# Expert weight streaming in the MoE part: ring loads issued in half-chunks, with the matching release and arrival counts

A Trainium2 kernel in raw Bass, reviewed for correctness before it was run.

## The reference

~~~python
import jax
import jax.numpy as jnp
from jax import lax
import numpy as np
D_MODEL = 1024
BATCH = 1
SEQ = 128
DEPTH = 2
DEC_BATCH = 1
DEC_SEQ = 512
PAST_LEN = 128
GRID_W = 64
HEAD_DIM = 64
A_HEADS = 6
A_KV = 2
A_GRP = A_HEADS // A_KV
C_HEADS = 6
C_KV = 2
C_GRP = C_HEADS // C_KV
B_GROUPS = 4
B_GROUP_CH = 64
B_WIDTH = B_GROUPS * B_GROUP_CH
A_Q = A_HEADS * HEAD_DIM
A_KVW = A_KV * HEAD_DIM
C_Q = C_HEADS * HEAD_DIM
C_KVW = C_KV * HEAD_DIM
N_BRANCH = 3
WINDOW = 128
BLOCK = 128
CHUNK = 128
N_EXPERTS = 16
EXPERT_FF = 1024
CAP_FACTOR = 2
ROPE_THETA = 10000.0
ROPE_FREQS = HEAD_DIM // 4
EPS = 1e-6
SPLIT_SIZES = (A_Q, A_KVW, A_KVW, B_WIDTH, B_WIDTH, C_Q, C_KVW, C_KVW, N_BRANCH * D_MODEL)
SPLIT_IDX = tuple(int(i) for i in np.cumsum(SPLIT_SIZES)[:-1])
IN_WIDTH = sum(SPLIT_SIZES)
kernel_name = 'hybrid_diffusion_prefix_step'
def rmsnorm(x, g):
    xf = x.astype(jnp.float32)
    y = xf * lax.rsqrt(jnp.mean(xf * xf, axis=-1, keepdims=True) + EPS)
    return (y * g.astype(jnp.float32)).astype(x.dtype)
def axial_angles(n_tok):
    rows = n_tok // GRID_W
    r = jnp.repeat(jnp.arange(rows, dtype=jnp.float32), GRID_W)
    col = jnp.tile(jnp.arange(GRID_W, dtype=jnp.float32), rows)
    freq = ROPE_THETA ** (-jnp.arange(ROPE_FREQS, dtype=jnp.float32) / ROPE_FREQS)
    return r[:, None] * freq, col[:, None] * freq
def rope_1d(x, ang):
    x1, x2 = x[..., :ROPE_FREQS], x[..., ROPE_FREQS:]
    cos, sin = jnp.cos(ang), jnp.sin(ang)
    return jnp.concatenate([x1 * cos - x2 * sin, x1 * sin + x2 * cos], axis=-1)
def axial_rope(x, ang_r, ang_c):
    shp = (ang_r.shape[0],) + (1,) * (x.ndim - 3) + (ROPE_FREQS,)
    xf = x.astype(jnp.float32)
    half = HEAD_DIM // 2
    out = jnp.concatenate([rope_1d(xf[..., :half], ang_r.reshape(shp)),
                           rope_1d(xf[..., half:], ang_c.reshape(shp))], axis=-1)
    return out.astype(x.dtype)
def softmax_with_sink(s, sink):
    if sink is None:
        return jax.nn.softmax(s, axis=-1)
    sk = sink.astype(jnp.float32)[:, :, None, None]
    m = jnp.maximum(jnp.max(s, axis=-1, keepdims=True), sk)
    e = jnp.exp(s - m)
    return e / (jnp.sum(e, axis=-1, keepdims=True) + jnp.exp(sk - m))
def block_attention(q, k, v, sink):
    b, s, kv, g, hd = q.shape
    nb = s // BLOCK
    qb = jnp.moveaxis(q.reshape(b, nb, BLOCK, kv, g, hd), 1, 0)
    def one_block(qi):
        sc = jnp.einsum('bqkgd,btkd->bkgqt', qi, k).astype(jnp.float32) * (HEAD_DIM ** -0.5)
        p = softmax_with_sink(sc, sink).astype(v.dtype)
        return jnp.einsum('bkgqt,btkd->bqkgd', p, v)
    out = lax.map(one_block, qb)
    return jnp.moveaxis(out, 0, 1).reshape(b, s, kv, g, hd)
def windowed_attention(q, k, v, ck, cv, sink):
    b, s, kv, g, hd = q.shape
    nb = s // BLOCK
    pad = ((0, 0), (BLOCK, BLOCK), (0, 0), (0, 0))
    kp = jnp.pad(k, pad).reshape(b, nb + 2, BLOCK, kv, hd)
    vp = jnp.pad(v, pad).reshape(b, nb + 2, BLOCK, kv, hd)
    kb = jnp.concatenate([kp[:, :-2], kp[:, 1:-1], kp[:, 2:]], axis=2)
    vb = jnp.concatenate([vp[:, :-2], vp[:, 1:-1], vp[:, 2:]], axis=2)
    qb = q.reshape(b, nb, BLOCK, kv, g, hd)
    scale = HEAD_DIM ** -0.5
    s_loc = jnp.einsum('bnqkgd,bnskd->bnkgqs', qb, kb).astype(jnp.float32) * scale
    qi = jnp.arange(BLOCK)[:, None]
    si = jnp.arange(3 * BLOCK)[None, :]
    band = jnp.abs(si - BLOCK - qi) <= WINDOW
    kpos = jnp.arange(nb)[:, None] * BLOCK - BLOCK + jnp.arange(3 * BLOCK)[None, :]
    inside = (kpos >= 0) & (kpos < s)
    mask = band[None] & inside[:, None, :]
    s_loc = jnp.where(mask[None, :, None, None], s_loc, -jnp.inf)
    s_ctx = jnp.einsum('bnqkgd,btkd->bnkgqt', qb, ck).astype(jnp.float32) * scale
    p = softmax_with_sink(jnp.concatenate([s_loc, s_ctx], axis=-1), sink).astype(v.dtype)
    o = (jnp.einsum('bnkgqs,bnskd->bnqkgd', p[..., :3 * BLOCK], vb)
         + jnp.einsum('bnkgqt,btkd->bnqkgd', p[..., 3 * BLOCK:], cv))
    return o.reshape(b, s, kv, g, hd)
def chunk_gmlp(u, v, v_norm_g, w_s, b_s):
    b, n, _ = u.shape
    nc = n // CHUNK
    u = jax.nn.gelu(u).reshape(b, nc, CHUNK, B_GROUPS, B_GROUP_CH)
    v = rmsnorm(jax.nn.gelu(v).reshape(b, nc, CHUNK, B_GROUPS, B_GROUP_CH), v_norm_g.reshape(B_GROUPS, B_GROUP_CH))
    sv = jnp.einsum('gpq,bnqgc->bnpgc', w_s, v) + b_s.T[:, :, None]
    return (u * sv).reshape(b, n, B_WIDTH)
def expert_choice_moe(h, w_router, b_router, w_gate, w_up, w_down):
    b, n, d = h.shape
    cap = CAP_FACTOR * n // N_EXPERTS
    aff = jax.nn.softmax((h @ w_router + b_router).astype(jnp.float32), axis=-1)
    vals, idx = lax.top_k(jnp.swapaxes(aff, 1, 2), cap)
    xg = jax.vmap(lambda xb, ib: xb[ib])(h, idx)
    hh = jax.nn.silu(jnp.einsum('becd,edf->becf', xg, w_gate)) * jnp.einsum('becd,edf->becf', xg, w_up)
    out = jnp.einsum('becf,efd->becd', hh, w_down) * vals[..., None].astype(h.dtype)
    return jax.vmap(lambda ib, ob: jnp.zeros((n, d), ob.dtype).at[ib.reshape(-1)].add(ob.reshape(-1, d)))(idx, out)
def trunk_layer(x, cond, P, l, ctx):
    b, s, _ = x.shape
    mod = (jax.nn.silu(cond) @ P['w_mod'][l] + P['b_mod'][l])[:, None, :]
    sh1, sc1, g1, sh2, sc2, g2 = jnp.split(mod, 6, axis=-1)
    h = rmsnorm(x, P['norm1_g'][l]) * (1 + sc1) + sh1
    aq, ak, av, bu, bv, cq, ck, cv, gl = jnp.split(h @ P['w_in'][l], SPLIT_IDX, axis=-1)
    aq = rmsnorm(aq.reshape(b, s, A_KV, A_GRP, HEAD_DIM), P['a_q_norm'][l])
    ak = rmsnorm(ak.reshape(b, s, A_KV, HEAD_DIM), P['a_k_norm'][l])
    av = av.reshape(b, s, A_KV, HEAD_DIM)
    cq = rmsnorm(cq.reshape(b, s, C_KV, C_GRP, HEAD_DIM), P['c_q_norm'][l])
    ck = rmsnorm(ck.reshape(b, s, C_KV, HEAD_DIM), P['c_k_norm'][l])
    cv = cv.reshape(b, s, C_KV, HEAD_DIM)
    sink = P['a_sink'][l].reshape(A_KV, A_GRP)
    ob = chunk_gmlp(bu, bv, P['b_v_norm'][l], P['b_ws'][l], P['b_bs'][l])
    if ctx is None:
        oa = block_attention(aq, ak, av, sink)
        oc = block_attention(cq, ck, cv, None)
        new = (ak, av, ck, cv)
    else:
        cak, cav, cck, ccv = ctx
        ang_r, ang_c = axial_angles(s)
        oa = windowed_attention(axial_rope(aq, ang_r, ang_c), axial_rope(ak, ang_r, ang_c), av, cak, cav, sink)
        oc = block_attention(axial_rope(cq, ang_r, ang_c),
                             jnp.concatenate([axial_rope(ck, ang_r, ang_c), cck], axis=1),
                             jnp.concatenate([cv, ccv], axis=1), None)
        new = None
    gates = jax.nn.sigmoid(gl.astype(jnp.float32)).astype(x.dtype).reshape(b, s, N_BRANCH, D_MODEL)
    merged = (gates[:, :, 0] * (oa.reshape(b, s, A_Q) @ P['w_a_o'][l])
              + gates[:, :, 1] * (ob @ P['w_b_o'][l])
              + gates[:, :, 2] * (oc.reshape(b, s, C_Q) @ P['w_c_o'][l]))
    x = x + g1 * (merged @ P['w_out'][l])
    h2 = rmsnorm(x, P['norm2_g'][l]) * (1 + sc2) + sh2
    x = x + g2 * expert_choice_moe(h2, P['w_router'][l], P['b_router'][l], P['w_gate'][l], P['w_up'][l], P['w_down'][l])
    return x, new
def setup_inputs(seed: int = 0) -> dict:
    key = jax.random.key(seed)
    ks = iter(jax.random.split(key, 40))
    def nrm(shape, scale=1.0):
        return jax.random.normal(next(ks), shape, jnp.float32) * scale
    def gain(shape):
        return 1.0 + nrm(shape, 0.02)
    D, E, F = D_MODEL, N_EXPERTS, EXPERT_FF
    return {
        'x_prompt': nrm((BATCH, SEQ, D)),
        'x_sample': nrm((DEC_BATCH, DEC_SEQ, D)),
        'cache_a_k': nrm((DEC_BATCH, DEPTH, PAST_LEN, A_KV, HEAD_DIM)),
        'cache_a_v': nrm((DEC_BATCH, DEPTH, PAST_LEN, A_KV, HEAD_DIM)),
        'cache_c_k': nrm((DEC_BATCH, DEPTH, PAST_LEN, C_KV, HEAD_DIM)),
        'cache_c_v': nrm((DEC_BATCH, DEPTH, PAST_LEN, C_KV, HEAD_DIM)),
        'c': nrm((DEC_BATCH, D)),
        'c_ctx': nrm((D,)),
        'norm1_g': gain((DEPTH, D)),
        'w_mod': nrm((DEPTH, D, 6 * D), 0.5 * D ** -0.5),
        'b_mod': nrm((DEPTH, 6 * D), 0.01),
        'w_in': nrm((DEPTH, D, IN_WIDTH), D ** -0.5),
        'a_q_norm': gain((DEPTH, HEAD_DIM)),
        'a_k_norm': gain((DEPTH, HEAD_DIM)),
        'a_sink': nrm((DEPTH, A_HEADS), 0.5),
        'b_v_norm': gain((DEPTH, B_WIDTH)),
        'b_ws': nrm((DEPTH, B_GROUPS, CHUNK, CHUNK), CHUNK ** -0.5),
        'b_bs': gain((DEPTH, B_GROUPS, CHUNK)),
        'c_q_norm': gain((DEPTH, HEAD_DIM)),
        'c_k_norm': gain((DEPTH, HEAD_DIM)),
        'w_a_o': nrm((DEPTH, A_Q, D), A_Q ** -0.5),
        'w_b_o': nrm((DEPTH, B_WIDTH, D), B_WIDTH ** -0.5),
        'w_c_o': nrm((DEPTH, C_Q, D), C_Q ** -0.5),
        'w_out': nrm((DEPTH, D, D), D ** -0.5),
        'norm2_g': gain((DEPTH, D)),
        'w_router': nrm((DEPTH, D, E), D ** -0.5),
        'b_router': nrm((DEPTH, E), 0.01),
        'w_gate': nrm((DEPTH, E, D, F), D ** -0.5),
        'w_up': nrm((DEPTH, E, D, F), D ** -0.5),
        'w_down': nrm((DEPTH, E, F, D), F ** -0.5),
    }
def reference(x_prompt, x_sample, cache_a_k, cache_a_v, cache_c_k, cache_c_v, c, c_ctx,
              norm1_g, w_mod, b_mod, w_in, a_q_norm, a_k_norm, a_sink, b_v_norm, b_ws, b_bs,
              c_q_norm, c_k_norm, w_a_o, w_b_o, w_c_o, w_out, norm2_g, w_router, b_router,
              w_gate, w_up, w_down):
    P = dict(norm1_g=norm1_g, w_mod=w_mod, b_mod=b_mod, w_in=w_in, a_q_norm=a_q_norm, a_k_norm=a_k_norm,
             a_sink=a_sink, b_v_norm=b_v_norm, b_ws=b_ws, b_bs=b_bs, c_q_norm=c_q_norm, c_k_norm=c_k_norm,
             w_a_o=w_a_o, w_b_o=w_b_o, w_c_o=w_c_o, w_out=w_out, norm2_g=norm2_g, w_router=w_router,
             b_router=b_router, w_gate=w_gate, w_up=w_up, w_down=w_down)
    y_prompt = x_prompt
    a_ks, a_vs, c_ks, c_vs = [], [], [], []
    for l in range(DEPTH):
        y_prompt, (ak, av, ck, cv) = trunk_layer(y_prompt, c_ctx[None, :], P, l, None)
        a_ks.append(ak)
        a_vs.append(av)
        c_ks.append(ck)
        c_vs.append(cv)
    y_sample = x_sample
    for l in range(DEPTH):
        y_sample, _ = trunk_layer(y_sample, c, P, l,
                                  (cache_a_k[:, l], cache_a_v[:, l], cache_c_k[:, l], cache_c_v[:, l]))
    new_a_k = jnp.stack(a_ks, axis=1)
    new_a_v = jnp.stack(a_vs, axis=1)
    new_c_k = jnp.stack(c_ks, axis=1)
    new_c_v = jnp.stack(c_vs, axis=1)
    return (y_prompt, y_sample, new_a_k, new_a_v, new_c_k, new_c_v)
_drawn_inputs = setup_inputs
def setup_inputs(seed=0):
    import zlib
    import numpy as np
    out = dict(_drawn_inputs(seed))
    spreads = {}
    factors = {'cache_a_k': 5.161,
     'cache_a_v': 4.39,
     'cache_c_k': 7.808,
     'cache_c_v': 7.114,
     'norm1_g': 2.931,
     'b_mod': 3.751,
     'a_q_norm': 8.0,
     'a_k_norm': 2.729,
     'a_sink': 8.0,
     'b_v_norm': 8.0,
     'b_bs': 8.0,
     'c_q_norm': 8.0,
     'c_k_norm': 2.906,
     'norm2_g': 6.106,
     'b_router': 8.0}
    for name, (base, spread) in spreads.items():
        noise = np.random.default_rng([zlib.crc32(name.encode()), seed]).standard_normal(out[name].shape)
        drawn = base * np.exp(spread * noise) if base else spread * noise
        out[name] = jnp.asarray(drawn.astype(out[name].dtype))
    for name, factor in factors.items():
        out[name] = (out[name] * factor).astype(out[name].dtype)
    return out
~~~

## The kernel before

This version passed the check below.

Parts that the change does not touch are left out, as marked.

~~~python
from contextlib import ExitStack
import concourse.bass as bass
from concourse import mybir
D = 1024
KB = D // 128
NS = 4
NT = NS + 1
DEPTH = 2
HD = 64
QKV = 1792
AQ, AK, AV, BU, BV, CQ, CK, CV = 0, 384, 512, 640, 896, 1152, 1536, 1664
MOD1, MOD2 = 4, 8
MODS = MOD1 + MOD2
QU = QKV // 256
GU = 3 * D // 256
WU = D // 256
E = 16
PAIRS = E // 2
CS, CP = 64, 16
CE = CS + CP
UB = 4
UNITS_E = 2 * 6 * E
AHEAD = 3
FFC = 6
RING = 3
STAGES = (1, 0, 2)
BRANCH = ((0, 1, 2), (6, 7), (3, 4, 5))
MIXER = [(("qkv", 0), 1), (("qkv", 1), 2),
         (("mod", 0), 0), (("mod", 1), 0), (("mod", 2), 0), (("qkv", 2), 1), (("mod", 3), 0), (("mod", 4), 0),
         (("mod", 5), 0), (("qkv", 3), 2), (("mod", 6), 0), (("mod", 7), 0),
         (("gate", 0), 1), (("o", 0), 0), (("gate", 1), 2), (("gate", 2), 1), (("gate", 3), 2), (("o", 1), 0),
         (("gate", 4), 1), (("gate", 5), 2), (("o", 2), 0), (("wo", 0), 1), (("wo", 1), 2)]
NEXT = [(("next", 0), 0), (("next", 1), 1), (("next", 2), 2), (("next", 3), 0)]
PRE = [([(("first", c), c) for c in range(3)] if l == 0 else []) + MIXER + (NEXT if l + 1 < DEPTH else [])
       for l in range(DEPTH)]
SLOT = [dict(p) for p in PRE]
TURN = [{c: sum(s == SLOT[l][c] for _, s in p[:i]) for i, (c, _) in enumerate(p)} for l, p in enumerate(PRE)]
BEFORE = [{c: next((d for d, s in p[:i][::-1] if s == SLOT[l][c]), None) for i, (c, _) in enumerate(p)}
          for l, p in enumerate(PRE)]
PRE_N = [[sum(s == b for _, s in p) for b in range(RING)] for p in PRE]
LOADED = [[sum(PRE_N[k][b] for k in range(l)) + l * (E * FFC // RING) for b in range(RING)] for l in range(DEPTH)]
LAST_PRE = [[[c for c, s in p if s == b][-1] for b in range(RING)] for p in PRE]
U_GATE = QU
U_WO = U_GATE + GU
UA = U_WO + WU
def unit_chunk(u):
    if u < U_GATE:
        return ("qkv", u // 2), u % 2
    if u < U_WO:
        return ("gate", (u - U_GATE) // 2), (u - U_GATE) % 2
    return ("wo", (u - U_WO) // 2), (u - U_WO) % 2
QG = QU * NT
QP = (QG + 1) // 2
QBANK = (0, 1, 6)
def qkv_group(g):
    u, i = divmod(g, NT)
    return u, i if u % 2 == 0 else NT - 1 - i
def qkv_half(g):
    if g ^ 1 >= QG:
        return 0
    (u, t), (v, s) = qkv_group(g), qkv_group(g ^ 1)
    return int((t, u) > (s, v))
SPLIT_AT = {-(-5 * u // 2): u + 1 for u in range(U_GATE - 1)}
SPLIT_AT[15] = U_GATE
MOD_AT = {3 + 4 * i: i for i in range(MOD2)}
FOLD_AT = {5 + 4 * i: i for i in range(MOD2)}
KA_AT = {25 + 2 * t: t for t in range(NT)}
def wo_group(w, t):
    return w * NT + t if w < 2 else 2 * NT + 2 * t + w - 2
H_M = 2 * NT
H_2 = 4 * NT
HQ = 6 * NT
NP = 2 * 3 * NT
UNITS = 2 * NP
GROUPS_G = GU * NT
EPS = 1e-6
SCALE = HD ** -0.5
def pair(j):
    n, g = divmod(j, 3)
    br, t = divmod(n, NT)
    if t == NS:
        blocks = [NS]
    elif br == 0:
        blocks = [b for b in (t - 1, t, t + 1) if 0 <= b < NS] + [NT]
    else:
        blocks = list(range(NS)) + [NT]
    return t, br, g, blocks
FILL = [[[], [], []] for _ in range(NP + 1)]
def put(j, gap, kind, i):
    FILL[j][gap].append((kind, i))
put(0, 0, "gate", 0)
put(0, 0, "gate", 1)
put(0, 0, "gate", 2)
for n, (j, gap) in enumerate([(j, gap) for j in (1, 2, 3) for gap in (0, 2)] + [(j, 0) for j in range(4, 15)]):
    put(j, gap, "gate", 3 + n)
for t in range(NT):
    put(2 + t, 0, "kc", t)
    put(4 + t, 1, "mlp", t)
    put(5 + t, 1, "mix", t)
for n, (j, gap) in enumerate([(6, 2), (7, 2), (8, 2), (9, 2)] + [(j, gap) for j in range(10, 15) for gap in range(3)] +
                             [(15, 0)]):
    put(j, gap, "proj", n)
LAGGED = lambda s: [x for o in range(20) for x in ([("gate", 20 * s + o)] + ([("proj", 20 * s + o - 1)] if o else []))] + \
    [("proj", 20 * s + 19)]
for n, (kind, i) in enumerate(LAGGED(1)):
    put(15 + (n + 1) // 3, (n + 1) % 3, kind, i)
TAIL = LAGGED(2)
put(NP, 0, *TAIL.pop(0))
put(NP, 1, *TAIL.pop(0))
SIDE_ORDER = [("ws", 0), ("ck", 0)] + [("ka", t) for t in range(NT)] + \
    [x for step in FILL for gap in step for x in gap if x[0] != "gate"] + [x for x in TAIL if x[0] != "gate"]
SIDE = {x: i for i, x in enumerate(SIDE_ORDER)}
NSIDE = len(SIDE_ORDER)
def build(nc, A, outs, scratch):
    f32 = mybir.dt.float32
    u32 = mybir.dt.uint32
    ALU = mybir.AluOpType
    ACT = mybir.ActivationFunctionType
    AX = mybir.AxisListType
    y_all, new_a_k, new_a_v, new_c_k, new_c_v = outs
    xs_d, xn_d, g_d = scratch
    x_out = [xs_d] * (DEPTH - 1) + [y_all]
    ctx = ExitStack()
    with ctx:
        def sb(name, shape, dt=f32):
            return ctx.enter_context(nc.sbuf_tensor(name, shape, dt))
        def sem(name):
            return ctx.enter_context(nc.semaphore(name))
        f32r = mybir.dt.float32r
        with ExitStack() as place:
            ringL = place.enter_context(nc.sbuf_tensor("ringL", [128, RING, KB, 512], f32r))
        ring = sb("ring", [128, RING, KB, 512])
        with ExitStack() as place:
            HTL = place.enter_context(nc.sbuf_tensor("HTL", [128, NT, KB, 128], f32r))
        X = sb("X", [128, NT * D])
        EP = sb("EP", [128, 4 * 640])
# ... lines 137 to 162 left out
        fold = sb("fold", [128, 32])
        mcol1 = sb("mcol1", [128, DEPTH, 3 * KB])
        modraw = sb("modraw", [128, 4 * KB])
        modcol = sb("modcol", [128, 2, KB, 2])
# ... lines 167 to 187 left out
        with ExitStack() as first:
            def sa(name, shape, dt=f32, scope=first):
                return scope.enter_context(nc.sbuf_tensor(name, shape, dt))
            with ExitStack() as rounded:
                HTH = sa("HTH", [128, NT, KB, 128], f32r, rounded)
            HT = sa("HT", [128, NT, KB, 128])
            WH = sa("WH", [128, 2, KB, 256], f32r)
            Y = sa("Y", [128, NT * QKV])
            SC = sa("SC", [128, 4096])
            QK = sa("QK", [128, 8 * 640 + 2 * 768])
        with ExitStack() as second:
            def sm_(name, shape, dt=f32):
                return second.enter_context(nc.sbuf_tensor(name, shape, dt))
# ... lines 201 to 210 left out
        U = SC[:, 1536:4096]
# ... lines 212 to 232 left out
        ps = ctx.enter_context(nc.psum_tensor("ps", [128, 8, 512], f32))
        psf = ps.rearrange("p b n -> p (b n)")
        turned_at = lambda v: 1536 + (512 * (v % 2) if pair(v // 2)[1] == 0 else 0)
        s_pair = psf[:, 0:1792].rearrange("p (k c) -> p k c", k=2)
        ring_ready = [sem(f"ring_ready{s}") for s in range(RING)]
        x_in = [sem(f"x_in{t}") for t in range(NT)]
        rope_in = sem("rope_in")
# ... lines 240 to 242 left out
        PARS = 7
# ... lines 244 to 277 left out
        side_done = sem("side_done")
        side_free = sem("side_free")
        hq_done = sem("hq_done")
        hq_free = [sem(f"hq_free{b}") for b in range(2)]
        ss_ready = sem("ss_ready")
        ms_ready = sem("ms_ready")
        sd_ready = sem("sd_ready")
        ROOTS = 2 * NT + 2
        xn_ready = sem("xn_ready")
        modcol_ready = sem("modcol_ready")
        ht_hi = sem("ht_hi")
        ht_lo = sem("ht_lo")
        mt_hi = sem("mt_hi")
        wa_hi = sem("wa_hi")
        wa_lo = sem("wa_lo")
        gelu_ready = sem("gelu_ready")
        sq_ready = sem("sq_ready")
        sq_used = sem("sq_used")
        rs_ready = sem("rs_ready")
        gained = sem("gained")
        qk_ready = sem("qk_ready")
        vg_ready = sem("vg_ready")
        v_ready = sem("v_ready")
        s_done = sem("s_done")
        bank_shared = sem("bank_shared")
        nm_ready = sem("nm_ready")
        e_ready = sem("e_ready")
        es_ready = sem("es_ready")
        pt_done = sem("pt_done")
        pt_evac = [sem(f"pt_evac{b}") for b in range(2)]
        p_ready = sem("p_ready")
        raw_ready = sem("raw_ready")
        pv_done = sem("pv_done")
        o_evac = sem("o_evac")
        merged_ready = sem("merged_ready")
        x_ready = sem("x_ready")
        rt_done = sem("rt_done")
        lg_ready = sem("lg_ready")
        pe_ready = sem("pe_ready")
        aff_ready = sem("aff_ready")
        afft_done = sem("afft_done")
        slots_ready = sem("slots_ready")
        slott_done = sem("slott_done")
        idx_ready = sem("idx_ready")
        moe_init = sem("moe_init")
        xg_ready = [sem(f"xg_ready{b}") for b in range(2)]
        xt_done = sem("xt_done")
        mq_done = sem("mq_done")
        mq_hi = sem("mq_hi")
        mq_free = [sem(f"mq_free{b}") for b in range(2)]
        hi_ready = sem("hi_ready")
        lo_ready = sem("lo_ready")
        unit_used = sem("unit_used")
        sil_ready = sem("sil_ready")
        hh_ready = sem("hh_ready")
        out_evac = [sem(f"out_evac{b}") for b in range(2)]
        mb_ready = sem("mb_ready")
        eo_saved = sem("eo_saved")
        dve_step = sem("dve_step")
        pool_step = sem("pool_step")
        waited = [sem(f"waited_{e}") for e in ("dve", "pe", "pool", "act")]
        def settle(engine, i):
            engine.sem_inc(waited[i], 1)
        def expert_src(l, c, e):
            w = (A["w_gate"], A["w_up"], A["w_gate"], A["w_up"], A["w_down"], A["w_down"])[c]
            n = (0, 0, 1, 1, 0, 1)[c]
            return w[l, e].rearrange("(k p) n -> p k n", p=128)[:, :, 512 * n:512 * n + 512]
        def chunk_src(l, c):
            kind, i = c
            k0, k1 = 0, KB
            if kind == "first":
                w, lo, n = A["w_mod"], 512 * i, 512
            elif kind == "next":
                l, w, lo, n = l + 1, A["w_mod"], 512 * i, 512
            elif kind == "mod":
                w, lo, n = A["w_mod"], 512 * (MOD1 + i), 512
            elif kind == "qkv":
                w, lo = A["w_in"], 512 * i
                n = min(512, QKV - lo)
            elif kind == "gate":
                w, lo, n = A["w_in"], QKV + D * STAGES[i // 2] + 512 * (i % 2), 512
            elif kind == "o":
                br = STAGES[i]
                w, lo, n, k0, k1 = A["w_o"], 0, D, BRANCH[br][0], BRANCH[br][-1] + 1
            else:
                w, lo, n = A["w_out"], 512 * i, 512
            return w[l].rearrange("(k p) n -> p k n", p=128)[:, k0:k1, lo:lo + n]
        def slot_as(l, c, k, n, buf=ring):
            return buf[:, SLOT[l][c]].rearrange("p k n -> p (k n)")[:, 0:k * n].rearrange("p (k n) -> p k n", k=k)
        def unit_cols(l, u, buf):
            c, h = unit_chunk(u)
            return slot_as(l, c, KB, chunk_src(l, c).shape[2], buf)[:, :, 256 * h:256 * h + 256]
        def arrived(engine, l, c):
            engine.wait_ge(ring_ready[SLOT[l][c]], 16 * (LOADED[l][SLOT[l][c]] + TURN[l][c] + 1))
        def qkv_out(copy, p):
            g = 2 * p
            (u, t), b = qkv_group(g), QBANK[p % 3]
            if g + 1 == QG:
                return copy(y[:, t, 256 * u:256 * u + 256], ps[:, b, 0:256])
            v, s = qkv_group(g + 1)
            if u == v:
                t = min(t, s)
                return copy(y[:, t:t + 2, 256 * u:256 * u + 256], ps[:, b].rearrange("p (t n) -> p t n", t=2))
            return copy(y[:, t, 256 * u:256 * u + 512], ps[:, b])
        def evacuated(engine, l, p):
            for b in range(3):
                n = len(range(b, p + 1, 3))
                if n:
                    engine.wait_ge(g_free[b], l * (QP // 3) + n + 1)
        def raw_of(j, b, first, s):
            if first and b == 0:
                return (s // 2) % RING, (s // 2) // RING
            m = 6 * b - 2 + s // 2
            return m % RING, 4 * j + m // RING
        block = ctx.enter_context(nc.Block())
        @block.sync
        def _(sp):
            sp.dma_start(condrow[0:KB], A["c"][0].rearrange("(k p) -> k p", p=128)).then_inc(cond_in, 16)
            sp.dma_start(condrow[KB:2 * KB], A["c_ctx"].rearrange("(k p) -> k p", p=128)).then_inc(cond_in, 16)
            for l in range(DEPTH):
                def released(c):
                    kind, i = c
                    if kind == "first":
                        sp.wait_ge(m_done, i + 1)
                    elif kind == "next":
                        sp.wait_ge(m_done, (l + 1) * MODS + i + 1)
                    elif kind == "mod":
                        sp.wait_ge(m_done, l * MODS + MOD1 + i + 1)
                    elif kind == "qkv":
                        sp.wait_ge(g_done, l * QG + min(2 * NT * (i + 1), QG))
                    elif kind == "gate":
                        sp.wait_ge(gt_done, l * GROUPS_G + 2 * NT * (i + 1))
                    elif kind == "o":
                        sp.wait_ge(side_done, l * NSIDE + SIDE["proj", 20 * i + 19] + 1)
                    else:
                        sp.wait_ge(wo_done, l * (WU * NT) + 2 * NT * (i + 1))
                for c, slot in PRE[l]:
                    if BEFORE[l][c] is not None:
                        released(BEFORE[l][c])
                    elif l:
                        sp.wait_ge(lo_ready, l * UNITS_E + 1 - 2 * (RING - 1 - slot))
                    if c == ("mod", 0):
                        sp.wait_ge(x_in[NT - 1], 16 * (l + 1))
                    src = chunk_src(l, c)
                    sp.dma_start(slot_as(l, c, src.shape[1], src.shape[2]), src).then_inc(ring_ready[slot], 16)
                    if c == ("first", 2):
                        sp.dma_start(HT_chunk, chunk_src(l, ("first", 3))).then_inc(first3_in, 16)
                def expert_chunk(m, slot, e, c):
                    sp.wait_ge(lo_ready, l * UNITS_E + 2 * m - 3)
                    sp.dma_start(ring[:, slot], expert_src(l, c, e)).then_inc(ring_ready[slot], 16)
                for c in range(4):
                    if c < RING:
                        released(LAST_PRE[l][c])
                        sp.dma_start(ring[:, c], expert_src(l, c, 0)).then_inc(ring_ready[c], 16)
                    else:
                        expert_chunk(c, c % RING, 0, c)
                with sp.Fori(1, E) as e:
                    for c in range(FFC):
                        expert_chunk(6 * e - 2 + c, (c + 1) % RING, e if c < 4 else e - 1, c)
                for c in (4, 5):
                    expert_chunk(6 * E - 6 + c, (c + 6 * E - 6) % RING, E - 1, c)
        @block.gpsimd
        def _(pool):
            pool.memset(ident[:, :], 0.0).then_inc(pool_step, 1)
            pool.memset(mask[:, :, :], 0.0).then_inc(pool_step, 1)
            pool.wait_ge(pool_step, 2)
            pool.affine_select(out=ident[:, :], in_=ident[:, :], compare_op=ALU.not_equal, fill=1.0, base=0,
                               pattern=[[-1, 128]], channel_multiplier=1).then_inc(const_ready, 1)
            pool.affine_select(out=mask[:, 0], in_=mask[:, 0], compare_op=ALU.is_ge, fill=-1.0e30, base=0,
                               pattern=[[1, 128]], channel_multiplier=-1).then_inc(const_ready, 1)
            pool.affine_select(out=mask[:, 1], in_=mask[:, 1], compare_op=ALU.is_ge, fill=-1.0e30, base=0,
                               pattern=[[-1, 128]], channel_multiplier=1).then_inc(const_ready, 1)
            pool.sem_inc(xt_done, 2)
            pool.dma_start(mcol1[:, :, :], A["mod1_cols"]).then_inc(mcol1_in, 16)
            for l in range(DEPTH):
                def par(dst, src):
                    pool.dma_start(dst, src).then_inc(par_ready, 16)
                def raw(dst, src):
                    pool.dma_start(dst, src).then_inc(raw_ready, 16)
                def load_params(l):
                    par(gain.rearrange("p a b d -> p (a b d)"), A["qk_gain"][bass.ds(l, 1)].to_broadcast([128, 4 * HD]))
                    par(vgain[:, :], A["b_v_norm"][bass.ds(l, 1)].to_broadcast([128, 256]))
                    par(sink[:, :], A["a_sink"][bass.ds(l, 1)].to_broadcast([128, 6]))
                    par(brt[:, :], A["b_router"][bass.ds(l, 1)].to_broadcast([128, E]))
                    par(bs[:, :], A["b_bs"][l])
                    par(cacheV[:, :, :], A["cache_v"][l])
                    par(wr[:, :, :], A["w_router"][l].rearrange("(k p) n -> p k n", p=128))
                raw(wsraw, A["b_ws"][l].rearrange("g p q -> p g q"))
                raw(ckraw, A["cache_k"][l])
                if l == 0:
                    load_params(0)
                def load_bias(i):
                    pool.dma_start(brow[:, i % 2], A["b_mod"][bass.ds(l, 1), 2 * D + 512 * i:2 * D + 512 * i + 512]
                                   .to_broadcast([2, 512])).then_inc(bias_in[i % 2], 16)
                def store_row(i):
                    pool.wait_ge(mrow_ready, l * MOD2 + i + 1)
                    settle(pool, 2)
                    a = (0, 2, 3, 1)[i // 2]
                    pool.dma_start(g_d[:, a, 512 * (i % 2):512 * (i % 2) + 512], brow[:, i % 2]).then_inc(g_saved, 16)
                    if i + 2 < MOD2:
                        pool.wait_ge(g_saved, 16 * (l * MOD2 + i + 1))
                        settle(pool, 2)
                        load_bias(i + 2)
                def gain_qk(br, t):
                    base = (AQ, CQ)[br]
                    if t == 0:
                        pool.wait_ge(sq_ready, l * 3 + (1, 3)[br])
                    for i, (lo, n) in enumerate(((0, 6), (384, 2))):
                        yh = y[:, t, base + lo:base + lo + 64 * n].rearrange("p (h d) -> p h d", h=n)
                        pool.tensor_tensor(yh, yh, gain[:, br, i:i + 1].to_broadcast([128, n, HD]), ALU.mult
                                           ).then_inc(gained, 1)
                def save_kv(br):
                    pool.wait_ge(qk_ready, l * 2 * NT + NT * (br + 1))
                    settle(pool, 2)
                    for dst, c in (((new_a_k, AK), (new_a_v, AV)), ((new_c_k, CK), (new_c_v, CV)))[br]:
                        pool.dma_start(dst[0, l].rearrange("s k d -> s (k d)"), y[:, NS, c:c + 128]
                                       ).then_inc(kv_saved[br], 16)
# ... lines 495 to 557 left out
                for u in range(AHEAD):
                    pool.wait_ge(hi_ready, l * UNITS_E + u + 1)
                    slot = raw_of(0, 0, True, u)[0]
                    pool.tensor_tensor(w_lo[:, u % UB], ring[:, slot, 4 * (u % 2):4 * (u % 2) + 4],
                                       w_hi[:, u % UB].bitcast(f32), ALU.subtract).then_inc(lo_ready, 1)
                for u in range(AHEAD):
                    pool.wait_ge(lo_ready, l * UNITS_E + u + 2)
                pool.wait_ge(idx_ready, l + 1)
                settle(pool, 2)
# ... lines 567 to 580 left out
                for e in range(3):
                    gather(e)
                if l + 1 < DEPTH:
                    load_params(l + 1)
                for e in range(E):
# ... lines 586 to 590 left out
        def _(pe):
# ... lines 592 to 596 left out
            def transposes(bank, srcs, done):
                for i, s in enumerate(srcs):
                    last = nc.tensor.transpose(ps[:, bank, 128 * i:128 * i + 128], s, ident[:, :])
                last.then_inc(done, 1)
            for l in range(DEPTH):
                def side(kind, i):
                    pe.wait_ge(side_free, l * NSIDE + SIDE[kind, i] + 1)
# ... lines 604 to 611 left out
                def first_group(at, c):
# ... lines 613 to 615 left out
                    else:
                        name = ("first" if at == 0 else "next", c)
                        k = max(at - 1, 0)
                        arrived(pe, k, name)
                        mod_group(at * MODS + c, ring[:, SLOT[k][name]])
                def first_row(at, c):
                    pe.wait_ge(part1_ready, at * MOD1 + c + 1)
# ... lines 623 to 639 left out
                def group(dst, u, t):
                    pe.wait_ge(wa_lo, l * UA + u + 1)
                    wl = unit_cols(l, u, ringL)
                    for k in range(KB):
                        for i, (a, w) in enumerate(((HTH, WH[:, u % 2, k]), (HTH, wl[:, k]), (HTL, WH[:, u % 2, k]))):
                            last = nc.tensor.matmul(dst, a[:, t, k], w, start=k == 0 and i == 0,
                                                    stop=k == KB - 1 and i == 2)
                    return last
                def turn_tile(first, t, srcs):
                    for h in range(2):
# ... lines 650 to 672 left out
                for g in range(QG):
# ... lines 674 to 692 left out
                    if g in MOD_AT:
                        i = MOD_AT[g]
                        arrived(pe, l, ("mod", i))
                        mod_group(l * MODS + MOD1 + i, ring[:, SLOT[l]["mod", i]])
                    if g in FOLD_AT:
                        fold_rows(FOLD_AT[g])
# ... lines 699 to 829 left out
                def route(t):
                    for h in range(2):
                        pe.wait_ge(hq_free[h], l * (HQ // 2) + 2 * NT + t + 2)
                    for k in range(KB):
                        last = nc.tensor.matmul(ps[:, 6, E * t:E * t + E], HT[:, t, k], wr[:, k],
                                                start=k == 0, stop=k == KB - 1)
                    return last
                def out_group(w, t):
                    g = wo_group(w, t)
# ... lines 839 to 848 left out
                for t in range(NT):
                    for w in (2, 3):
                        out_group(w, t)
                    if t >= 2:
                        h2_tile(t - 2)
                        if t >= 3:
                            route(t - 3)
                ahead = l + 1 < DEPTH
                if ahead:
                    first_group(l + 1, 0)
# ... lines 859 to 897 left out
                def chunk(n, u0, lhs, bank):
                    for half in range(2):
                        pe.wait_ge(lo_ready, l * UNITS_E + n + (half + 2))
                        for k in range(4):
                            kb, u = 4 * half + k, u0 + half
# ... lines 903 to 946 left out
                for h in range(2):
                    pe.wait_ge(out_evac[h], l * E + E - 1)
                    chunk(UNITS_E - 4 + 2 * h, 2 * h, hT, 6 + h)
        @block.scalar
        def _(act):
# ... lines 952 to 958 left out
            for l in range(DEPTH):
# ... lines 960 to 977 left out
                def split(u):
# ... lines 979 to 984 left out
                    elif u >= 2:
                        act.wait_ge(g_done, l * QG + NT * (u - 1))
                    nc.scalar.activation(WH[:, u % 2], unit_cols(l, u, ring), ACT.Copy).then_inc(wa_hi, 1)
                def first_part(at, c):
                    act.wait_ge(m_done, at * MODS + c + 1)
# ... lines 990 to 1105 left out
                        if o >= 4 * NT + 2:
                            act.wait_ge(merged_ready, l * 8 * NT + o - 4 * NT - 1)
                        dst = gate_s[:, o % 2]
                    nc.scalar.activation(dst, ps[:, 6, 0:256], ACT.Tanh, scale=0.5).then_inc(gs_ready, 1)
                def mixed_out(t):
                    act.wait_ge(side_done, l * NSIDE + SIDE["mix", t] + 1)
                    nc.scalar.activation(qoT[:, 6:8, 128 * t:128 * t + 128],
                                         ps[:, 7, 0:256].rearrange("p (s n) -> p s n", s=2), ACT.Copy).then_inc(side_free, 1)
                def extra(kind, i):
                    if kind == "gate":
                        gate(i)
                    elif kind == "mix":
                        mixed_out(i)
                    elif kind == "kc":
                        qk_out(1, i)
                for j in range(NP + 1):
                    for kind, i in FILL[j][0]:
                        extra(kind, i)
                    if j < NP:
                        exps(j, 0)
                    for kind, i in FILL[j][1]:
                        extra(kind, i)
                    if j:
                        turned(j - 1)
                    if j < NP:
                        exps(j, 1)
                    for kind, i in FILL[j][2]:
                        extra(kind, i)
                def merged_out(t):
                    for h in range(2):
                        act.wait_ge(hq_done, l * HQ + H_M + 2 * t + h + 1)
                        nc.scalar.activation(HTH[:, t, 4 * h:4 * h + 4], ps[:, 2 + h].rearrange("p (s n) -> p s n", s=4),
                                             ACT.Copy, scale=0.5).then_inc(mt_hi, 1)
                for kind, i in TAIL:
                    extra(kind, i)
                    if kind == "proj" and i > GROUPS_G - NT:
                        merged_out(i - GROUPS_G + NT - 1)
                merged_out(NT - 1)
                def h2_out(t):
                    act.wait_ge(hq_done, l * HQ + H_2 + 2 * t + 1)
                    nc.scalar.activation(HT[:, t, 0:4], ps[:, 2].rearrange("p (s n) -> p s n", s=4),
                                         ACT.Copy).then_inc(hq_free[0], 1)
                for w in range(1, WU):
                    split(U_WO + w)
                for t in range(NT):
                    act.wait_ge(x_ready, l * WU * NT + wo_group(WU - 1, t) + 1)
                    square(1, t)
                    root(NT + 2 + t, rs5[:, t:t + 1], st5[:, t:t + 1])
                    if t >= 2:
                        h2_out(t - 2)
                if l + 1 < DEPTH:
                    first_part(l + 1, 0)
                h2_out(NT - 2)
                h2_out(NT - 1)
                act.wait_ge(lg_ready, l + 1)
                nc.scalar.activation(aff, aff, ACT.Exp).then_inc(pe_ready, 1)
                if l + 1 < DEPTH:
                    first_row(l + 1, 0)
                    for c in range(1, MOD1):
                        first_part(l + 1, c)
                        first_row(l + 1, c)
                    first_cols(l + 1)
                def hi(n, u, raw):
                    act.wait_ge(ring_ready[raw[0]], 16 * LOADED[l][raw[0]] + 16 * (raw[1] + PRE_N[l][raw[0]] + 1))
                    act.wait_ge(unit_used, l * UNITS_E + (n + 1))
                    nc.scalar.activation(w_hi[:, u % UB], ring[:, raw[0], 4 * (u % 2):4 * (u % 2) + 4],
                                         ACT.Copy).then_inc(hi_ready, 1)
                def used(n):
                    act.wait_ge(unit_used, l * UNITS_E + (n + 1 + UB))
                def parts(dst, n):
                    for h in range(2):
                        act.wait_ge(mq_done, l * 64 + (n + h + 1))
                        nc.scalar.activation(dst[:, 0, 4 * h:4 * h + 4], ps[:, 4 + h, 0:4 * CE].rearrange("p (k n) -> p k n", k=4),
                                             ACT.Copy).then_inc(mq_hi, 1)
                def step(j, b, first, last_pair):
                    e = 2 * j + b
                    start = b == 0 and first
                    n = 0 if start else 12 * e - 4
                    for s in range(8 if start else 12):
                        hi(n + s + AHEAD, s + AHEAD, raw_of(j, b, first, s + AHEAD))
                        if s == 1 and not start:
                            parts(hT, 4 * e)
                        if s in (2, 6):
                            used(n + s - 1)
                            nc.scalar.activation(sil[0:CE, s // 4], ps[0:CE, s // 4], ACT.Silu).then_inc(sil_ready, 1)
                        if s == (7 if start else 8) and not (b and last_pair):
                            parts(xT, 4 * e + 2)
                act.wait_ge(moe_init, l * 2 + 2)
                for s in range(2):
                    act.dma_start(g2bc[64 * s:64 * s + 64], g_d[s, 1:2, :].to_broadcast([64, D])).then_inc(g2_ready, 16)
                for u in range(AHEAD):
                    hi(u, u, raw_of(0, 0, True, u))
                parts(xT, 0)
                act.wait_ge(idx_ready, l + 1)
                step(0, 0, True, False)
                step(0, 1, True, False)
                with act.Fori(1, PAIRS - 1) as j:
                    step(j, 0, False, False)
                    step(j, 1, False, False)
                step(PAIRS - 1, 0, False, True)
                step(PAIRS - 1, 1, False, True)
                parts(hT, 62)
                hi(UNITS_E - 1, 3, raw_of(PAIRS - 1, 1, False, 15))
        @block.vector
        def _(dve):
            for s in (g_free[0], g_free[1], g_free[2], wo_free[0], wo_free[1], side_free, hq_free[0], hq_free[1],
                      mq_free[0], mq_free[1], lo_ready, ss_ready):
                dve.sem_inc(s, 1)
            dve.wait_ge(const_ready, 3)
            dve.wait_ge(cond_done, 1)
            nc.vector.memset(condT[:, :, :], 0.0).then_inc(fold_ready, 1)
            dve.wait_ge(fold_ready, 1)
            nc.vector.tensor_copy(condT[:, :, 0:2], ps[:, 7, 0:16].rearrange("p (s k) -> p k s", s=2)).then_inc(cond_ready, 1)
            nc.vector.tensor_reduce(fold[:, :], ident.rearrange("p (j s) -> p s j", j=4), axis=AX.X, op=ALU.add
                                    ).then_inc(fold_ready, 1)
            nc.vector.tensor_copy(identr[:, :], ident[:, :])
            nc.vector.tensor_copy(maskr[:, :, :], mask[:, :, :]).then_inc(round_ready, 1)
            steps = [0]
            TT, TS, STT = nc.vector.tensor_tensor, nc.vector.tensor_scalar, nc.vector.scalar_tensor_tensor
            for l in range(DEPTH):
                def link(ins):
                    steps[0] += 1
                    ins.then_inc(dve_step, 1)
                    dve.wait_ge(dve_step, steps[0])
                def mark(ins):
                    steps[0] += 1
                    ins.then_inc(dve_step, 1)
# ... lines 1233 to 1250 left out
                def split(u):
                    dve.wait_ge(wa_hi, l * UA + u + 1)
                    TT(unit_cols(l, u, ringL), unit_cols(l, u, ring), WH[:, u % 2].bitcast(f32), ALU.subtract
                       ).then_inc(wa_lo, 1)
                def mean(i, t):
# ... lines 1256 to 1523 left out
                dve.wait_ge(idx_ready, l + 1)
                def lo(n, u, raw):
                    dve.wait_ge(hi_ready, l * UNITS_E + (n + 1))
                    TT(w_lo[:, u % UB], ring[:, raw[0], 4 * (u % 2):4 * (u % 2) + 4], w_hi[:, u % UB].bitcast(f32),
                       ALU.subtract).then_inc(lo_ready, 1)
                def parts(dst, n):
                    for h in range(2):
# ... lines 1531 to 1533 left out
                def weighted(e, b, h, n, first=False):
                    dve.wait_ge(unit_used, l * UNITS_E + (n + 1 + UB))
                    if h == 0 and not first:
                        dve.wait_ge(eo_saved, l * (16 * E) + (16 * e - 16))
# ... lines 1538 to 1540 left out
                def step(j, b, first, last_pair):
# ... lines 1542 to 1544 left out
                    for s in range(8 if start else 12):
                        if s in (4, 8) or (s == 7 and start):
                            h = 0 if s == 4 else 1
                            dve.wait_ge(sil_ready, l * 32 + (2 * e + h + 1))
                            dve.wait_ge(unit_used, l * UNITS_E + (n + 4 * h + 4 + UB))
                            TT(hh[0:CE, 512 * h:512 * h + 512], sil[0:CE, h], ps[0:CE, 2 + h], ALU.mult).then_inc(hh_ready, 1)
                        if s == 1 and not (first and b < 2):
# ... lines 1552 to 1568 left out
                step(PAIRS - 1, 1, False, True)
                weighted(E - 2, 0, 1, UNITS_E - 5)
                parts(hT, 62)
                lo(UNITS_E - 1, 3, raw_of(PAIRS - 1, 1, False, 15))
                weighted(E - 1, 1, 0, UNITS_E - 3)
                weighted(E - 1, 1, 1, UNITS_E - 1)
def kernel(**inputs):
    import numpy as np
    import concourse.bacc as bacc
    from concourse.bass_utils import run_bass_kernel_spmd as run
    a = {k: np.asarray(v) for k, v in inputs.items()}
    by_pair = lambda w: w.reshape(DEPTH, 2, 3, HD, D).transpose(0, 2, 1, 3, 4).reshape(DEPTH, 6 * HD, D)
    a["w_o"] = np.concatenate([by_pair(a.pop("w_a_o")), by_pair(a.pop("w_c_o")), a.pop("w_b_o")], axis=1)
    a["qk_gain"] = np.concatenate([a.pop("a_q_norm"), a.pop("a_k_norm"), a.pop("c_q_norm"), a.pop("c_k_norm")], axis=1)
    flat = lambda v: v[0].reshape(DEPTH, 128, 128)
    a["cache_k"] = np.stack([flat(a.pop("cache_a_k")), flat(a.pop("cache_c_k"))], axis=2)
    a["cache_v"] = np.stack([flat(a.pop("cache_a_v")), flat(a.pop("cache_c_v"))], axis=2)
# ... lines 1586 to 1595 left out
    a["rope"] = table.reshape(128, 2, NT, HD)
    cols = lambda v: v.reshape(DEPTH, -1, 128).transpose(2, 0, 1)
    a["mod1_cols"] = np.concatenate([cols(a["b_mod"][:, 0:2 * D]), cols(a.pop("norm1_g"))], axis=2)
    nc = bacc.Bacc("TRN2", target_bir_lowering=False, num_devices=1)
    f32 = mybir.dt.float32
    arrays, aps = {}, {}
    for k, v in a.items():
        arrays[f"in_{k}"] = np.ascontiguousarray(v)
        aps[k] = nc.dram_tensor(f"in_{k}", v.shape, f32, kind="ExternalInput").ap()
    shapes = [(640, D)] + [(1, DEPTH, 128, 2, HD)] * 4
    outs = [nc.dram_tensor(f"out_{i}", s, f32, kind="ExternalOutput").ap() for i, s in enumerate(shapes)]
    scratch = [nc.dram_tensor(n, s, f32, kind="Internal").ap()
# ... lines 1608 to 1610 left out
    y = r.results[0]["out_0"]
    return (y[None, 512:640], y[None, 0:512]) + tuple(r.results[0][f"out_{i}"] for i in range(1, len(shapes)))
~~~

## The change

Each expert weight chunk of `[128, 8, 512]` is now fetched as two DMAs of four k-blocks each, which matches the unit that `hi` and `lo` consume. A half can be reloaded as soon as its own unit has been split, which for half 0 is one unit earlier than before. The first unit of a chunk can also start when its half has landed, without waiting for the whole chunk. `LOADED` and the wait in `hi` are rescaled to two increments of 16 per expert chunk.

~~~diff
--- before.py
+++ after.py
@@ -37,9 +37,9 @@
 TURN = [{c: sum(s == SLOT[l][c] for _, s in p[:i]) for i, (c, _) in enumerate(p)} for l, p in enumerate(PRE)]
 BEFORE = [{c: next((d for d, s in p[:i][::-1] if s == SLOT[l][c]), None) for i, (c, _) in enumerate(p)}
           for l, p in enumerate(PRE)]
 PRE_N = [[sum(s == b for _, s in p) for b in range(RING)] for p in PRE]
-LOADED = [[sum(PRE_N[k][b] for k in range(l)) + l * (E * FFC // RING) for b in range(RING)] for l in range(DEPTH)]
+LOADED = [[sum(PRE_N[k][b] for k in range(l)) + l * (2 * E * FFC // RING) for b in range(RING)] for l in range(DEPTH)]
 LAST_PRE = [[[c for c, s in p if s == b][-1] for b in range(RING)] for p in PRE]
 U_GATE = QU
 U_WO = U_GATE + GU
 UA = U_WO + WU
@@ -337,12 +337,12 @@
         pool_step = sem("pool_step")
         waited = [sem(f"waited_{e}") for e in ("dve", "pe", "pool", "act")]
         def settle(engine, i):
             engine.sem_inc(waited[i], 1)
-        def expert_src(l, c, e):
+        def expert_src(l, c, e, h):
             w = (A["w_gate"], A["w_up"], A["w_gate"], A["w_up"], A["w_down"], A["w_down"])[c]
             n = (0, 0, 1, 1, 0, 1)[c]
-            return w[l, e].rearrange("(k p) n -> p k n", p=128)[:, :, 512 * n:512 * n + 512]
+            return w[l, e].rearrange("(k p) n -> p k n", p=128)[:, 4 * h:4 * h + 4, 512 * n:512 * n + 512]
         def chunk_src(l, c):
             kind, i = c
             k0, k1 = 0, KB
             if kind == "first":
@@ -422,14 +422,18 @@
                     sp.dma_start(slot_as(l, c, src.shape[1], src.shape[2]), src).then_inc(ring_ready[slot], 16)
                     if c == ("first", 2):
                         sp.dma_start(HT_chunk, chunk_src(l, ("first", 3))).then_inc(first3_in, 16)
                 def expert_chunk(m, slot, e, c):
-                    sp.wait_ge(lo_ready, l * UNITS_E + 2 * m - 3)
-                    sp.dma_start(ring[:, slot], expert_src(l, c, e)).then_inc(ring_ready[slot], 16)
+                    for h in range(2):
+                        sp.wait_ge(lo_ready, l * UNITS_E + 2 * m - 4 + h)
+                        expert_half(slot, e, c, h)
+                def expert_half(slot, e, c, h):
+                    sp.dma_start(ring[:, slot, 4 * h:4 * h + 4], expert_src(l, c, e, h)).then_inc(ring_ready[slot], 16)
                 for c in range(4):
                     if c < RING:
                         released(LAST_PRE[l][c])
-                        sp.dma_start(ring[:, c], expert_src(l, c, 0)).then_inc(ring_ready[c], 16)
+                        for h in range(2):
+                            expert_half(c, 0, c, h)
                     else:
                         expert_chunk(c, c % RING, 0, c)
                 with sp.Fori(1, E) as e:
                     for c in range(FFC):
@@ -1165,9 +1169,9 @@
                         first_part(l + 1, c)
                         first_row(l + 1, c)
                     first_cols(l + 1)
                 def hi(n, u, raw):
-                    act.wait_ge(ring_ready[raw[0]], 16 * LOADED[l][raw[0]] + 16 * (raw[1] + PRE_N[l][raw[0]] + 1))
+                    act.wait_ge(ring_ready[raw[0]], 16 * LOADED[l][raw[0]] + 16 * (raw[1] * 2 + PRE_N[l][raw[0]] + u % 2 + 1))
                     act.wait_ge(unit_used, l * UNITS_E + (n + 1))
                     nc.scalar.activation(w_hi[:, u % UB], ring[:, raw[0], 4 * (u % 2):4 * (u % 2) + 4],
                                          ACT.Copy).then_inc(hi_ready, 1)
                 def used(n):
~~~

## The check

The check is the build for the chip, then a run in the instruction-level simulator with its race detector on. The run must end, and the outputs must be finite and agree with the reference within bounds. The ways it can end:

A. it passes
B. a data race: two accesses to the same memory (SBUF, PSUM or DRAM) that nothing orders, a PSUM bank conflict among them
C. a semaphore race: a wait that different increments can meet, or an increment or clear that is not ordered with a wait and can change what the wait sees
D. deadlock or hang: instructions wait on each other for ever, whether the build finds the cycle, the simulator stops, or the run times out
E. NaN or inf turns up in an output or on the way
F. wrong values: finite, but they differ from the reference by more than the check allows
G. a read of memory that was never written or still holds another tile's data, or an access out of bounds
H. the build refuses the kernel: no space, an operand or instruction that the hardware rules do not allow, or a check of the builder such as low-precision accumulation
I. the chip stops the program with an error

## The review, before the run

**Release of the ring (WAR).** Chunk m takes the slot of chunk m-3, whose units are 2m-6 and 2m-5. `lo_ready` starts at 1 (`dve.sem_inc`), so unit 2m-6+h is finished when `lo_ready` reaches `l * UNITS_E + 2 * m - 4 + h`, which is the new wait. For m=3 this gives 2 and 3, so units 0 and 1 are done. `lo` runs after `hi` of the same unit, so both readers of the half have finished. Safe.

**Totals.** There are 96 expert chunks over 3 slots, so 32 chunks and 64 increments per slot per layer. `2 * E * FFC // RING` is 64. `PRE_N` is [14, 8, 8] for layer 0, so `LOADED[1]` is [78, 72, 72], and `arrived` uses the same table. The last unit has slot 2, turn 31 and u=3, so `hi` waits for 31·2 + 8 + 1 + 1 = 72 increments. That is exactly what was issued. Safe.

**Parity.** `n` is 0 or `12 * e - 4`, always even, so `u % 2` is the parity of the unit and picks the half that is read. Safe.

**Shapes.** `ring[:, slot, 4 * h:4 * h + 4]` and the `expert_src` slice are both `[128, 4, 512]`, and together the halves cover the old chunk. `raw[1] * 2` is ordinary arithmetic on the loop value. Safe.

**Deadlock.** Half h of chunk m waits only for units of chunk m-3, whose halves were issued earlier on the same queue. The release for the next layer, `l * UNITS_E + 1 - 2 * (RING - 1 - slot)`, counts units and does not change. No cycle.

**Arrival (RAW) through `ring_ready[slot]`.** This deserves the least trust. Before the change, one chunk was in flight per slot semaphore, because the next load of a slot waited for both units of the old one. Now several DMAs increment one semaphore with no wait that orders their completions.

The first case is the prologue. `for h in range(2): expert_half(c, 0, c, h)` issues both halves back to back. In layer 0, slot 0, the semaphore stands at 16·14 = 224. `hi` for unit 0 waits for 16·(0 + 14 + 0 + 1) = 240. The increment of half 0 can take 224 to 240, but so can the increment of half 1. Nothing makes half 0 land first.

The Trainium skill's page "DMA: Bandwidth & Descriptors" says that completion is not FIFO per issuing engine. It also says that two in-flight DMAs sharing a semaphore can meet a wait with a mixture of their engines' increments. Issue order on `sp` therefore does not repair this.

The second case is steady state. Half 1 of chunk m is held only by `lo` of unit 2m-5, an old occupant, so half 0 of chunk m may still be in flight.

The third case crosses chunks. Half 0 of chunk m+3 waits for `lo_ready` 2m+2, which means unit 2m is done. That unit needed only half 0 of chunk m, so half 1 of chunk m may still be outstanding. The wait in `hi` for unit 2m+1 could then be met by the next chunk's increment, and the unit would read stale bytes.

Elsewhere the kernel separates overlapping transfers that it waits for one by one: `ring_ready` per slot, `x_in` per tile, `bias_in[i % 2]`, and `first3_in` beside the ring load. The new code lacks that separation per half. With a `ring_ready` per slot and half, each semaphore would have one load in flight.

**DVE and Pool readers.** They read the ring only after `hi_ready`, so they inherit the weakness of the wait in `hi` and add none.

**PSUM, numerics, initialisation.** PSUM banks, matmul flags and the hi/lo arithmetic are untouched. Every ring byte is still written before use if the waits mean what they intend.

A simulator that completes these DMAs in issue order would give correct values. The detector should nevertheless object to a wait at a partial count while both increments are outstanding.

Chances: A 0.16, B 0.06, C 0.72, D 0.02, E 0.005, F 0.015, G 0.005, H 0.01, I 0.005.

Forecast: C

## The result

The version failed with a semaphore race.

~~~text
SemaphoreRace: Activation (I-14057) waits for semaphore $100 ring_ready0 >= 240, which can be met by SP (I-114) (incremented it to 240) and also by SP (I-115) (incremented it to 256): on hardware the wait may pass after either.
~~~

## The repair

A later version passed the same check. Against the failing version:

~~~diff
--- before.py
+++ after.py
@@ -32,19 +32,19 @@
          (("gate", 4), 1), (("gate", 5), 2), (("o", 2), 0), (("wo", 0), 1), (("wo", 1), 2)]
 NEXT = [(("next", 0), 0), (("next", 1), 1), (("next", 2), 2), (("next", 3), 0)]
 PRE = [([(("first", c), c) for c in range(3)] if l == 0 else []) + MIXER + (NEXT if l + 1 < DEPTH else [])
        for l in range(DEPTH)]
 SLOT = [dict(p) for p in PRE]
 TURN = [{c: sum(s == SLOT[l][c] for _, s in p[:i]) for i, (c, _) in enumerate(p)} for l, p in enumerate(PRE)]
 BEFORE = [{c: next((d for d, s in p[:i][::-1] if s == SLOT[l][c]), None) for i, (c, _) in enumerate(p)}
           for l, p in enumerate(PRE)]
 PRE_N = [[sum(s == b for _, s in p) for b in range(RING)] for p in PRE]
-LOADED = [[sum(PRE_N[k][b] for k in range(l)) + l * (2 * E * FFC // RING) for b in range(RING)] for l in range(DEPTH)]
+LOADED = [[sum(PRE_N[k][b] for k in range(l)) for b in range(RING)] for l in range(DEPTH)]
 LAST_PRE = [[[c for c, s in p if s == b][-1] for b in range(RING)] for p in PRE]
 U_GATE = QU
 U_WO = U_GATE + GU
 UA = U_WO + WU
 def unit_chunk(u):
     if u < U_GATE:
         return ("qkv", u // 2), u % 2
     if u < U_WO:
         return ("gate", (u - U_GATE) // 2), (u - U_GATE) % 2
@@ -229,18 +229,19 @@
         ckraw = QK[:, 2 * D + 512:2 * D + 768].rearrange("p (b q) -> p b q", b=2)
         junk1 = QK[:, 3 * D:4 * D]
         modbc = QK[:, 2 * D:6 * D].rearrange("p (a s d) -> p a s d", a=2, s=2)
         condrow = EP[0:16, 1024:1152]
         ps = ctx.enter_context(nc.psum_tensor("ps", [128, 8, 512], f32))
         psf = ps.rearrange("p b n -> p (b n)")
         turned_at = lambda v: 1536 + (512 * (v % 2) if pair(v // 2)[1] == 0 else 0)
         s_pair = psf[:, 0:1792].rearrange("p (k c) -> p k c", k=2)
         ring_ready = [sem(f"ring_ready{s}") for s in range(RING)]
+        half_ready = [[sem(f"half_ready{s}{h}") for h in range(2)] for s in range(RING)]
         x_in = [sem(f"x_in{t}") for t in range(NT)]
         rope_in = sem("rope_in")
         cond_in = sem("cond_in")
         const_ready = sem("const_ready")
         par_ready = sem("par_ready")
         PARS = 7
         mcol1_in = sem("mcol1_in")
         first3_in = sem("first3_in")
         part1_ready = sem("part1_ready")
@@ -421,19 +422,19 @@
                     src = chunk_src(l, c)
                     sp.dma_start(slot_as(l, c, src.shape[1], src.shape[2]), src).then_inc(ring_ready[slot], 16)
                     if c == ("first", 2):
                         sp.dma_start(HT_chunk, chunk_src(l, ("first", 3))).then_inc(first3_in, 16)
                 def expert_chunk(m, slot, e, c):
                     for h in range(2):
                         sp.wait_ge(lo_ready, l * UNITS_E + 2 * m - 4 + h)
                         expert_half(slot, e, c, h)
                 def expert_half(slot, e, c, h):
-                    sp.dma_start(ring[:, slot, 4 * h:4 * h + 4], expert_src(l, c, e, h)).then_inc(ring_ready[slot], 16)
+                    sp.dma_start(ring[:, slot, 4 * h:4 * h + 4], expert_src(l, c, e, h)).then_inc(half_ready[slot][h], 16)
                 for c in range(4):
                     if c < RING:
                         released(LAST_PRE[l][c])
                         for h in range(2):
                             expert_half(c, 0, c, h)
                     else:
                         expert_chunk(c, c % RING, 0, c)
                 with sp.Fori(1, E) as e:
                     for c in range(FFC):
@@ -1164,19 +1165,19 @@
                 act.wait_ge(lg_ready, l + 1)
                 nc.scalar.activation(aff, aff, ACT.Exp).then_inc(pe_ready, 1)
                 if l + 1 < DEPTH:
                     first_row(l + 1, 0)
                     for c in range(1, MOD1):
                         first_part(l + 1, c)
                         first_row(l + 1, c)
                     first_cols(l + 1)
                 def hi(n, u, raw):
-                    act.wait_ge(ring_ready[raw[0]], 16 * LOADED[l][raw[0]] + 16 * (raw[1] * 2 + PRE_N[l][raw[0]] + u % 2 + 1))
+                    act.wait_ge(half_ready[raw[0]][u % 2], 16 * l * (E * FFC // RING) + 16 * (raw[1] + 1))
                     act.wait_ge(unit_used, l * UNITS_E + (n + 1))
                     nc.scalar.activation(w_hi[:, u % UB], ring[:, raw[0], 4 * (u % 2):4 * (u % 2) + 4],
                                          ACT.Copy).then_inc(hi_ready, 1)
                 def used(n):
                     act.wait_ge(unit_used, l * UNITS_E + (n + 1 + UB))
                 def parts(dst, n):
                     for h in range(2):
                         act.wait_ge(mq_done, l * 64 + (n + h + 1))
                         nc.scalar.activation(dst[:, 0, 4 * h:4 * h + 4], ps[:, 4 + h, 0:4 * CE].rearrange("p (k n) -> p k n", k=4),
~~~

## Which parts matter

Each of these was run through the same check:

- only the part of the repair at lines 41 to 41 (from `LOADED = [[sum(PRE_N[k][b] for k in range(l)) + l * (2 * E * FFC // RI`) of the failing version: failed with a semaphore race, as before
- only the part of the repair at lines 238 to 238 (from `x_in = [sem(f"x_in{t}") for t in range(NT)]`) of the failing version: failed with a semaphore race, as before
- the repair without its part at lines 41 to 41 (from `LOADED = [[sum(PRE_N[k][b] for k in range(l)) + l * (2 * E * FFC // RI`) of the failing version: deadlocked ("DeadlockException: Deadlock detected! / simulate(): machine quiescent with 19 timeline(s) still parked — deadlock: /   core 0 I-14451: parked on SemWait { wait: SyncWait { sync_type: semaphore, id: 101, ant_name: Some("ring_ready1"), wait_mode: sem_ge_imm, wait_value: Some(1168), wait_reg: None }, receive_overhead_ns: 8 }")
- the repair without its part at lines 430 to 430 (from `sp.dma_start(ring[:, slot, 4 * h:4 * h + 4], expert_src(l, c, e, h)).t`) of the failing version: deadlocked ("DeadlockException: Deadlock detected! / simulate(): machine quiescent with 14 timeline(s) still parked — deadlock: /   core 0 I-123: parked on SemWait { wait: SyncWait { sync_type: semaphore, id: 216, ant_name: Some("lo_ready"), wait_mode: sem_ge_imm, wait_value: Some(2), wait_reg: None }, receive_overhead_ns: 0 }")
- the repair without its part at lines 1173 to 1173 (from `act.wait_ge(ring_ready[raw[0]], 16 * LOADED[l][raw[0]] + 16 * (raw[1] `) of the failing version: deadlocked ("DeadlockException: Deadlock detected! / simulate(): machine quiescent with 14 timeline(s) still parked — deadlock: /   core 0 I-123: parked on SemWait { wait: SyncWait { sync_type: semaphore, id: 216, ant_name: Some("lo_ready"), wait_mode: sem_ge_imm, wait_value: Some(2), wait_reg: None }, receive_overhead_ns: 0 }")

## Why

**The fault.** Each expert chunk is now two DMAs that increment one semaphore: `expert_half` ends in `.then_inc(ring_ready[slot], 16)` for both values of `h`. The reader waits for an intermediate count: `16 * (raw[1] * 2 + PRE_N[l][raw[0]] + u % 2 + 1)`. That count is meant to say "half `u % 2` has landed", but it says only that enough increments have arrived. No wait orders the completions of the two halves.

**The message, counted.** In layer 0, slot 0 takes 14 loads before the experts: `("first", 0)`, eight `mod`, three `o` and two `next` chunks. `ring_ready0` therefore stands at 224. The prologue `for h in range(2): expert_half(c, 0, c, h)` then issues both halves of chunk 0 with no wait between them. They are the 15th and 16th increments, which the tool shows as SP I-114 (to 240) and I-115 (to 256).

`hi` for unit 0 has `raw` (0, 0) and `u` 0, so it waits for 16·(0 + 14 + 0 + 1) = 240. No other wait in layer 0 has that value on this slot: `arrived` stops at `TURN` 13, which is 224. If some engines' increments for half 1 arrive before others' for half 0, 240 is reached while half 0 is still in flight.

The old code had one load per chunk. From chunk 3 on, each load of a slot was held until both units of the previous occupant were split, and the first three were held by `released(LAST_PRE[l][c])`, so the semaphore had one expert increment outstanding.

By the code, the same weakness continues past the prologue. The release of half 1 of chunk m looks only at units of chunk m-3. The release of half 0 of chunk m+3 needs `lo_ready` 2m+2, which is reached when unit 2m is split, without unit 2m+1, so half 1 of chunk m may still be outstanding. The run stopped at the first report, so these later trips are not run.

**What removes it.** Two lines of the repair split the signal. The load now increments `half_ready[slot][h]`, and `hi` waits on `half_ready[raw[0]][u % 2]` for `16 * l * (E * FFC // RING) + 16 * (raw[1] + 1)`. Within a layer, the next load on one of these semaphores is half h of chunk m+3. It waits for `lo` of unit 2m+h, which follows `hi` of that unit, which waited for the full count. Between layers, the wait for `l * UNITS_E + 1 - 2 * (RING - 1 - slot)` covers both units of the slot's last chunk. One increment is outstanding at a time, so this is a cure and does not merely silence the check.

These two lines need each other, and either one missing deadlocks:

- With the load still on `ring_ready`, `hi` waits for a `half_ready` that nothing increments.
- With `hi` still on `ring_ready`, it waits for 240 on a semaphore whose count stops at 224.

In both runs unit 0 is never split, `lo_ready` stays at 1, and I-123 parks on `lo_ready` >= 2. By its number, a few after I-115 on SP, that is the wait in front of half 0 of chunk 3: 2·3 - 4 + 0.

**The other two parts.** `LOADED` does not touch the race; changed alone, the version failed as before. Its expert term must be removed because expert loads no longer count in `ring_ready`. Without that part, layer 1 waits for 16·(8 + 64 + 0 + 1) = 1168 on `ring_ready1`, the value in that deadlock. Eight loads in layer 0 and six in layer 1 reach only 224. Declaring `half_ready` alone also changes nothing, but the two decisive lines need the name.

**Not settled.** The declaration was not removed on its own, and whether the halves ever complete out of order on a chip was not run.

## On a chip

Yes, it could do harm: the Trainium skill's page "DMA: Bandwidth & Descriptors" says completion is not FIFO per issuing engine, and that two in-flight DMAs sharing one semaphore let a wait pass early, with stale partitions observed on trn2. `hi` could then convert bytes of the slot's previous occupant into `w_hi`, giving wrong products with no error. That consequence follows from the code and was not run on a chip.

## The review in hindsight

The review was right, and its first case is the reported one to the number: 224, a wait for 240, and half 1 able to supply the increment meant for half 0. The deciding step was to stop treating `hi`'s wait as a count and to ask which increments can meet it: "Nothing makes half 0 land first." It first confirmed that totals, parity and the release for overwriting are correct, and then turned to the meaning of a partial count. It also named the cure that later passed, a semaphore per slot and half.

Its second and third cases follow from the release arithmetic, but the run stopped before it could show them. It did not mention that moving the expert increments off `ring_ready` also requires the expert term to be taken out of `LOADED`, which the run without that part shows by deadlock.

## What to carry to other kernels

When one DMA is split into pieces, ask of every wait on its semaphore which outstanding increments can meet it; right totals and issue order on one queue do not make an intermediate count name a particular piece. Where a wait must name one particular transfer, give each transfer that can be in flight at the same time its own semaphore, as the skill's DMA page advises, and check that the next increment on it is held until the reader has passed the previous one. When increments move to another semaphore, move the waits and every base count derived from the old totals with them: each such part left behind here deadlocked.
